# A change to a kernel

A Trainium2 kernel in Tile. Each change is traced through the code before it is run; then its result is given, and at the end why.

## The inputs

From the reference program:

~~~python
D_MODEL = 1024
BATCH = 1
SEQ = 512
DEPTH = 2
N_A_LAYERS = DEPTH // 2
N_B_LAYERS = DEPTH - N_A_LAYERS
D_SSM = D_MODEL
SSM_GROUP = 16
N_GROUPS = D_SSM // SSM_GROUP
STATE = 64
N_HEADS = 16
HEAD_DIM = 64
D_ATT = N_HEADS * HEAD_DIM
D_FF = 2816
CONV_W = 3
Q_BLOCK = 128
EPS = 1e-6
DT_MIN = 1e-3
DT_MAX = 1e-1
kernel_name = "yoco_s5_stickbreaking_convffn"
_drawn_inputs = setup_inputs
def setup_inputs(seed: int = 0) -> dict:
    key = jax.random.key(seed)
    ks = jax.random.split(key, 24)
    f32 = jnp.float32
    nrm = lambda k, shape, s: jax.random.normal(k, shape, f32) * s
    n_idx = jnp.arange(STATE, dtype=f32)
    return {
        "x": jax.random.normal(ks[0], (BATCH, SEQ, D_MODEL), f32),
        "norm_mix": 1.0 + nrm(ks[1], (DEPTH, D_MODEL), 0.02),
        "norm_ffn": 1.0 + nrm(ks[2], (DEPTH, D_MODEL), 0.02),
        "norm_kv": 1.0 + nrm(ks[3], (D_MODEL,), 0.02),
        "norm_final": 1.0 + nrm(ks[4], (D_MODEL,), 0.02),
        "ssm_w_in": nrm(ks[5], (N_A_LAYERS, D_MODEL, D_SSM), D_MODEL ** -0.5),
        "ssm_a_re": -0.5 * jnp.exp(nrm(ks[6], (N_A_LAYERS, N_GROUPS, STATE), 0.05)),
        "ssm_a_im": math.pi * n_idx + nrm(ks[7], (N_A_LAYERS, N_GROUPS, STATE), 0.01),
        "ssm_log_dt": jax.random.uniform(ks[8], (N_A_LAYERS, N_GROUPS), f32,
                                         minval=math.log(DT_MIN), maxval=math.log(DT_MAX)),
        "ssm_b_re": nrm(ks[9], (N_A_LAYERS, N_GROUPS, STATE, SSM_GROUP), (2 * SSM_GROUP) ** -0.5),
        "ssm_b_im": nrm(ks[10], (N_A_LAYERS, N_GROUPS, STATE, SSM_GROUP), (2 * SSM_GROUP) ** -0.5),
        "ssm_c_re": nrm(ks[11], (N_A_LAYERS, N_GROUPS, SSM_GROUP, STATE), (2 * STATE) ** -0.5),
        "ssm_c_im": nrm(ks[12], (N_A_LAYERS, N_GROUPS, SSM_GROUP, STATE), (2 * STATE) ** -0.5),
        "ssm_d": nrm(ks[13], (N_A_LAYERS, N_GROUPS, SSM_GROUP), 1.0),
        "ssm_w_glu": nrm(ks[14], (N_A_LAYERS, D_SSM, 2 * D_MODEL), D_SSM ** -0.5),
        "kv_w": nrm(ks[15], (D_MODEL, 2 * D_ATT), D_MODEL ** -0.5),
        "attn_w_q": nrm(ks[16], (N_B_LAYERS, D_MODEL, D_ATT), D_MODEL ** -0.5),
        "attn_w_o": nrm(ks[17], (N_B_LAYERS, D_ATT, D_MODEL), D_ATT ** -0.5),
        "ffn_w_up": nrm(ks[18], (DEPTH, D_MODEL, 2 * D_FF), D_MODEL ** -0.5),
        "ffn_conv_w": nrm(ks[19], (DEPTH, CONV_W, 1, D_FF), CONV_W ** -0.5),
        "ffn_conv_b": nrm(ks[20], (DEPTH, D_FF), 0.01),
        "ffn_w_down": nrm(ks[21], (DEPTH, D_FF, D_MODEL), D_FF ** -0.5),
    }
def setup_inputs(seed=0):
    import zlib
    import numpy as np
    out = dict(_drawn_inputs(seed))
    spreads = {}
    factors = {'norm_mix': 5.397,
     'norm_ffn': 2.792,
     'norm_kv': 5.365,
     'norm_final': 2.871,
     'ssm_a_re': 8.0,
     'ssm_b_re': 3.203,
     'ssm_b_im': 3.168,
     'ssm_c_re': 3.215,
     'ssm_c_im': 3.161,
     'ffn_conv_b': 8.0}
    for name, (base, spread) in spreads.items():
        noise = np.random.default_rng([zlib.crc32(name.encode()), seed]).standard_normal(out[name].shape)
        drawn = base * np.exp(spread * noise) if base else spread * noise
        out[name] = __import__('jax').numpy.asarray(drawn.astype(out[name].dtype))
    for name, factor in factors.items():
        out[name] = (out[name] * factor).astype(out[name].dtype)
    return out
~~~

## The kernel

This version passes the check below. Parts that the changes do not touch are left out, as marked.

~~~python
from contextlib import ExitStack
import concourse.bass as bass
import concourse.tile as tile
from concourse import mybir
from concourse._compat import with_exitstack
F32 = mybir.dt.float32
F32R = mybir.dt.float32r
I32 = mybir.dt.int32
AF = mybir.ActivationFunctionType
ALU = mybir.AluOpType
MUL, ADD, SUB, MAX, MIN = ALU.mult, ALU.add, ALU.subtract, ALU.max, ALU.min
PSUM = bass.MemoryType.PSUM
DRAM = bass.MemoryType.DRAM
P = 128
S = 512
KT = 8
NH = 16
FT = 22
FF_CHUNKS = ((0, 8), (8, 15), (15, 22))
EPS = 1e-6
AW = 22
TP = {"ta": 10, "tb": 6}
EARLY = 5
MAGIC = 12582912.0
NMIX0, NFFN0, NKV, NMIX1, NFFN1, NFIN = range(6)
def bc(ap, axis, shape):
    return ap.unsqueeze(axis).to_broadcast(shape)
@with_exitstack
def trunk(ctx: ExitStack, tc: tile.TileContext, A, out):
    nc = tc.nc
    V, SC, PE, GP = nc.vector, nc.scalar, nc.tensor, nc.gpsimd
    const = ctx.enter_context(tc.tile_pool(name="const", bufs=1))
    wp = ctx.enter_context(tc.tile_pool(name="wp", bufs=3))
    tp = ctx.enter_context(tc.tile_pool(name="tp", bufs=1))
    sm = ctx.enter_context(tc.tile_pool(name="sm", bufs=2))
    dr = ctx.enter_context(tc.tile_pool(name="dr", bufs=3, space=DRAM))
    cur = {}
    class Work:
        def __init__(self, name, space=None, **bufs):
            self.name, self.space, self.bufs = name, space, bufs
        def __enter__(self):
            kw = {"space": self.space} if self.space else {}
            self.pool = tc.tile_pool(name=self.name, bufs=1, **kw)
            cur["p" if self.space else "w"] = (self.pool.__enter__(), self.bufs)
        def __exit__(self, *a):
            self.pool.__exit__(*a)
    def Banks(name, **bufs):
        return Work(name, PSUM, **bufs)
    def T(name, dt=F32, tag=None):
        if tag in TP:
            return tp.tile([P, S], dt, tag=tag, name=name, bufs=TP[tag])
        pool, bufs = cur["w"]
        return pool.tile([P, S], dt, tag=tag, name=name, bufs=bufs[tag])
    def N(name, tag, bufs):
        return sm.tile([P, S], F32, tag=tag, name=name, bufs=bufs)
    def B(name, tag="b"):
        pool, bufs = cur["p"]
        return pool.tile([P, S], F32, tag=tag, name=name, bufs=bufs[tag])
    def mm(o, lhsT, rhs, start, stop):
        PE.matmul(o, lhsT=lhsT, rhs=rhs, start=start, stop=stop, skip_group_check=True)
    def stt(o, a, s, b, op0, op1, eng=None):
        (eng or V).scalar_tensor_tensor(out=o, in0=a, scalar=s, in1=b, op0=op0, op1=op1)
    def tt(o, a, b, op, eng=None):
        (eng or V).tensor_tensor(out=o, in0=a, in1=b, op=op)
    def ts(o, a, s1, s2=None, op0=MUL, op1=None):
        if s2 is None:
            V.tensor_scalar(out=o, in0=a, scalar1=s1, scalar2=None, op0=op0)
        else:
            V.tensor_scalar(out=o, in0=a, scalar1=s1, scalar2=s2, op0=op0, op1=op1)
    par = const.tile([P, 168], F32, name="par")
    nc.sync.dma_start(out=par, in_=A["par"])
    cst = par[:, 0:48].rearrange("p (i k) -> p i k", i=6)
    x = const.tile([P, KT, S], F32, name="x")
    for k in range(0, KT, 2):
        nc.sync.dma_start(out=x[:, k:k + 2], in_=A["xT"][:, k:k + 2])
    ident = const.tile([P, P], F32, name="ident")
    nc.scalar.dma_start(out=ident, in_=A["ident"])
    ones = const.tile([P, P], F32, name="ones")
    GP.memset(ones, 1.0)
    def gcol(i, k):
        return cst[:, i, k:k + 1]
    def load_split(src, cols, gain=None, name="w", dma=None):
        raw = wp.tile([P, 8 * P], F32, tag="raw", name=name + "r", bufs=3)[:, :cols * P]
        (dma or nc.sync).dma_start(out=raw, in_=src)
        if gain is not None:
            i, ks = gain if isinstance(gain, tuple) else (gain, slice(0, KT))
            g = cst[:, i, ks]
            n = ks.stop - ks.start
            r3 = raw.rearrange("p (k n) -> p k n", k=n)
            tt(r3, r3, bc(g, 2, [P, n, 8 * P // n]), MUL)
        hi = wp.tile([P, 8 * P], F32R, tag="hi", name=name + "h")[:, :cols * P]
        lo = wp.tile([P, 8 * P], F32R, tag="lo", name=name + "l")[:, :cols * P]
        SC.copy(out=hi, in_=raw)
        tt(lo, raw, hi, SUB)
        return hi, lo
    def gemm(bank, w, xs, k0=0, k1=KT):
        hi, lo = w
        for k in range(k0, min(k1, len(xs))):
            xh, xl = xs[k]
            c = slice(k * P, (k + 1) * P)
            mm(bank, hi[:, c], xh, k == 0, False)
            mm(bank, hi[:, c], xl, False, False)
            mm(bank, lo[:, c], xh, False, k == k1 - 1)
    def split_x(k, gain, perm=False):
        xk = x[:, k]
        tag = "ta" if k < 5 else "tb"
        h, l = T("xh", F32R, tag), T("xl", F32R, tag)
        ho, lo_ = h, l
# ... lines 109 to 112 left out
        if gain is None:
            SC.copy(out=ho, in_=xk)
            tt(lo_, xk, ho, SUB)
        else:
            SC.activation(out=ho, in_=xk, func=AF.Copy, scale=gcol(gain, k))
            stt(lo_, xk, gcol(gain, k), ho, MUL, SUB)
        return h, l
    def rstd(b, stag="st"):
        v = sm.tile([P, 4], F32, name="sv")
        ts(v, b[:, 0:4], 1.0 / 1024.0, EPS, MUL, ADD)
        it = sm.tile([P, 4], I32, name="si")
        ts(it, v.bitcast(I32), 1, op0=ALU.logical_shift_right)
        f = sm.tile([P, 4], F32, name="sf")
        V.tensor_copy(out=f, in_=it)
        yi = sm.tile([P, 4], I32, name="sy")
        ts(yi, f, -1.0, 1597463007.0, MUL, ADD)
        r = sm.tile([P, 4], F32, name="sr0")
        V.tensor_copy(out=r, in_=yi.bitcast(F32))
        for n in range(3):
            q = sm.tile([P, 4], F32, name="sq2")
            tt(q, r, r, MUL)
            stt(q, q, -0.5, v, MUL, MUL)
            r2 = sm.tile([P, 4], F32, name=f"sr{n + 1}")
            stt(r2, q, 1.5, r, ADD, MUL)
            r = r2
        dg = N("dg", "sq", 1)
        dg3 = dg.rearrange("p (a c) -> p a c", c=P)
        tt(dg3, bc(ident, 1, [P, 4, P]), bc(r, 2, [P, 4, P]), MUL)
        b2 = B("rbp", stag)
        mm(b2, ones, dg, True, True)
        rb = N("rb", "rb", 1)
        SC.copy(out=rb, in_=b2)
        return rb, r
    class Stat:
        def __init__(self):
            self.acc = None
        def add(self, k):
            sq = N("sq", "sq", 1) if self.acc is not None else N("acc", "acc", 1)
            SC.activation(out=sq, in_=x[:, k], func=AF.Square)
            if self.acc is None:
                self.acc = sq
            else:
                tt(self.acc, self.acc, sq, ADD)
        def finish(self, stag="st"):
            b = B("stat", stag)
            for i in range(4):
                mm(b[:, i:i + 1], self.acc[:, i * P:(i + 1) * P], ones[:, 0:1], True, True)
            return rstd(b, stag)
    def s5(st_next):
        with Banks("s5p", st=1, u=2, kk=1, bt=1, v=1, y=1, yt=1), \
                tc.tile_pool(name="s5", bufs=1) as sp, ExitStack() as wctx:
            def L(name, shape, bufs=None, dt=F32):
                return sp.tile([P] + shape, dt, name=name, **({"bufs": bufs} if bufs else {}))
            ldt, are, aim = par[:, 48:80], par[:, 80:112], par[:, 112:144]
            sd, eye16 = par[:, 144:152], par[:, 152:168]
            nid = L("nid", [P], dt=F32R)
            SC.activation(out=nid, in_=ident, func=AF.Copy, scale=-1.0)
            def T16(name, tag):
                return T(name, tag=tag).rearrange("p (a h) -> p a h", h=16)
            br, bi, ci = T16("br", "p"), T16("bi", "p"), T16("ci", "wv")
            cr = L("cr", [32, 16])
            def v4(t, a=4):
                return t.rearrange("p (a b) -> p a b", a=a)
            u8s, ys = [], []
            xs, sq, bus = [], [], []
            for k in range(KT):
                xg = T("xg", tag="ys")
                SC.activation(out=xg.rearrange("p (j c) -> p j c", j=8),
                              in_=x[:, k].rearrange("p (c j) -> p j c", j=8)[:, ::-1], func=AF.Copy,
                              scale=gcol(NMIX0, k))
                xs.append(xg)
            for k in range(KT):
                t = T("sq", tag="ys")
                SC.activation(out=t, in_=x[:, k], func=AF.Square)
                sq.append(t)
            wis = []
            def w_load(n, q):
                raw = wp.tile([P, 8 * P], F32, tag="raw", name="wi", bufs=3)
                q.dma_start(out=raw, in_=A["w_in"][n])
                wis.append(raw)
            w_load(0, GP)
            w_load(1, nc.sync)
            for t, n in ((br, "b_re"), (bi, "b_im"), (cr, "c_re"), (ci, "c_im")):
                nc.sync.dma_start(out=t, in_=A[n])
            w_load(2, nc.sync)
            def w_in(n):
                if n > 2:
                    w_load(n, GP)
                raw = wis[n]
                bu = B("u", "u")
                for k in range(KT):
                    mm(bu, raw[:, k * P:k * P + P], xs[k], k == 0, k == KT - 1)
                bus.append(bu)
            def u_out(n):
                u = T("u", tag="ta")
                tt(u.rearrange("p (j c) -> p j c", j=8), bus[n].rearrange("p (j c) -> p j c", j=8),
                   rb.rearrange("p (c j) -> p j c", j=8)[:, ::-1], MUL)
                us = dr.tile([8, 16, 8, 64], F32, tag="us", name="us")
                nc.sync.dma_start(out=us.rearrange("j h g c -> (h g) j c"), in_=u.rearrange("p (j c) -> p j c", j=8))
                u8 = T("u8", tag="ta")
                nc.sync.dma_start(out=u8, in_=us.rearrange("j h g c -> (j h) (g c)"))
                u8s.append(u8)
            w_in(0)
            bst = B("stat", "st")
            for k in range(KT):
                for i in range(4):
                    mm(bst[:, i:i + 1], sq[k][:, i * P:(i + 1) * P], ones[:, 0:1], k == 0 and i == 0, k == KT - 1)
            w_in(1)
            rb, _ = rstd(bst)
            u_out(0)
            u_out(1)
            small, blocks = [], []
            def s32(dt=F32):
                i = len(small)
                if i % 16 == 0:
                    blocks.append(T("small", tag=("rv", "xv", "y8")[i // 16]))
                small.append(blocks[-1][:, 32 * (i % 16):32 * (i % 16) + 32])
                return small[i] if dt == F32 else small[i].bitcast(dt)
            def op2(a, b, op):
                o = s32()
                tt(o, a, b, op)
                return o
            zc, k, r, p = s32(), s32(), s32(), s32()
            def exp_acc(z):
# ... lines 237 to 248 left out
                stt(o, p, 1.0, e.bitcast(F32), ADD, MUL)
                return o
            dt = exp_acc(ldt)
            mag = exp_acc(op2(are, dt, MUL))
# ... lines 253 to 278 left out
            ts(sg, sg, -1.0, 1.0, MUL, ADD)
            sq = op2(b0, sg, MUL)
            cq = op2(sg, sq, SUB)
            cosp = op2(op2(cs_, cq, MUL), op2(sn, sq, MUL), SUB)
            sinp = op2(op2(sn, cq, MUL), op2(cs_, sq, MUL), ADD)
            abr, abi = op2(mag, cosp, MUL), op2(mag, sinp, MUL)
            den = op2(op2(are, are, MUL), op2(aim, aim, MUL), ADD)
# ... lines 286 to 294 left out
            def cmul(xr, xi, yr, yi, o_r, o_i, tmp):
                ta, tb = tmp
                tt(ta, xr, yr, MUL)
                tt(tb, xi, yi, MUL)
                tt(o_r, ta, tb, SUB)
                tt(ta, xr, yi, MUL)
                tt(tb, xi, yr, MUL)
                tt(o_i, ta, tb, ADD)
            pwr, pwi, pws = L("pwr", [32, 9]), L("pwi", [32, 9]), L("pws", [32, 9])
            V.memset(pwr[:, :, 0], 1.0)
# ... lines 305 to 308 left out
            for lo, n in ((2, 1), (3, 2), (5, 4)):
                b_ = lo - 1
                sh = [P, 32, n]
                cmul(pwr[:, :, 1:1 + n], pwi[:, :, 1:1 + n],
                     pwr[:, :, b_:b_ + 1].to_broadcast(sh), pwi[:, :, b_:b_ + 1].to_broadcast(sh),
                     pwr[:, :, lo:lo + n], pwi[:, :, lo:lo + n], (pt1[:, :, :n], pt2[:, :, :n]))
            tt(pws, pwr, pwi, ADD)
            sh16 = [P, 32, 16]
            tmpa, tmpb, bbr, bbi = T16("tmpa", "bn"), T16("tmpb", "bn"), T16("bbr", "bt"), T16("bbi", "bt")
            cmul(br, bi, bc(fr, 2, sh16), bc(fi, 2, sh16), bbr, bbi, (tmpa, tmpb))
            bar, bad, bas = L("bar", [32, 16]), L("bad", [32, 16]), L("bas", [32, 16])
            cmul(bbr, bbi, bc(abr, 2, sh16), bc(abi, 2, sh16), bar, tmpb, (tmpa, bas))
            tt(bad, tmpb, bar, SUB)
            tt(bas, tmpb, bar, ADD)
            bdr, bdi = L("bdr", [32, 32]), L("bdi", [32, 32])
            GP.memset(bdr, 0.0)
            GP.memset(bdi, 0.0)
            for g2 in range(2):
                rows, cols = slice(64 * g2, 64 * g2 + 64), slice(g2, 32, 2)
                SC.copy(out=bdr[rows, :, cols], in_=bbr[rows])
                SC.copy(out=bdi[rows, :, cols], in_=bbi[rows])
            cdn, cs2 = L("cdn", [32, 16]), L("cs2", [32, 16])
            tt(cdn, cr, ci, SUB)
            tt(cs2, ci, cr, ADD)
            mg2 = op2(mag, mag, MUL)
            mg4 = op2(mg2, mg2, MUL)
            mg8 = L("mg8", [32])
            tt(mg8, mg4, mg4, MUL)
            rot = L("rot", [9, 2, 32])
            V.tensor_copy(out=rot[:, 0, 0], in_=cosp)
            V.tensor_copy(out=rot[:, 0, 1], in_=sinp)
            ra, rb_ = s32(), s32()
            for i in range(8):
# ... lines 342 to 345 left out
                stt(rot[:, i + 1, 1], er, 2.0, ei, MUL, MUL)
            tb = L("tb", [2, 32, 64])
            V.memset(tb[:, 0, :, 0:1], 1.0)
            V.memset(tb[:, 1, :, 0:1], 0.0)
            sp2 = wctx.enter_context(tc.tile_pool(name="s5w", bufs=2))
            sh8 = [P, 4, 8, 16]
            def v5(t):
                return t.rearrange("p (a e h) -> p a e h", a=4, e=8)
            def rotations(half):
                hp = slice(16 * half, 16 * half + 16)
                tbh = tb[:, :, hp]
                for lv in range(6):
                    n = 1 << lv
                    sh = [P, 2, 16, n]
                    q1, q2 = (wp.tile([P, 8 * P], F32, tag=t, name="tq")
                              .rearrange("p (r q c) -> p r q c", r=2, q=16)[:, :, :, :n] for t in ("hi", "lo"))
                    er, ei = rot[:, 3 + lv, 0], rot[:, 3 + lv, 1]
                    for q_, e_ in ((q1, er), (q2, ei)):
                        if lv < 5:
                            tt(q_, tbh[:, :, :, :n], e_[:, hp].unsqueeze(1).unsqueeze(3).to_broadcast(sh), MUL)
                        else:
                            for i in range(16):
                                SC.activation(out=q_[:, :, i], in_=tbh[:, :, i, :n], func=AF.Copy,
                                              scale=e_[:, 16 * half + i:16 * half + i + 1])
                    tt(tbh[:, 0, :, n:2 * n], q1[:, 0], q2[:, 1], SUB)
                    tt(tbh[:, 1, :, n:2 * n], q1[:, 1], q2[:, 0], ADD)
            unit = {}
            def operators(n):
                pr = slice(4 * n, 4 * n + 4)
                cmr, cmn = T("cmr", tag="tb"), T("cmn", tag="tb")
                k1, k2 = T("k1", tag="k"), T("k2", tag="k")
                tt(v5(k1), bc(cr[:, pr], 2, sh8), bc(pws[:, pr, 0:8], 3, sh8), MUL)
                tt(v5(k2), bc(cs2[:, pr], 2, sh8), bc(pwi[:, pr, 0:8], 3, sh8), MUL)
                tt(cmr, k1, k2, SUB)
                k3 = T("k3", tag="k")
                tt(v5(k3), bc(cdn[:, pr], 2, sh8), bc(pwr[:, pr, 0:8], 3, sh8), MUL)
                tt(cmn, k3, k1, SUB)
                bk = B("kk", "kk")
                for q in range(4):
                    o = bk[32 * q:32 * q + 32, 0:128]
                    mm(o, bdr[:, 4 * n + q], v4(cmr)[:, q], True, False)
                    mm(o, bdi[:, 4 * n + q], v4(cmn)[:, q], False, True)
                kx = sp2.tile([P, 240], F32, name="kx", bufs=1)
                GP.memset(kx[:, 0:112], 0.0)
                SC.copy(out=kx[:, 112:240], in_=bk[:, 0:128])
                stt(kx[:, 112:128], eye16, sd[:, n:n + 1], kx[:, 112:128], MUL, ADD)
                ksc = dr.tile([4, 8, 16, 2, 128], F32, tag="ks", name="ks")
                for q in range(4):
                    k0 = kx[32 * q:32 * q + 32, 0:128]
                    win = bass.AP(k0.tensor, k0.offset, [list(k0.ap[0]), [16, 8], [1, 128]])
                    nc.sync.dma_start(out=ksc[q].rearrange("i h g c -> (h g) i c"), in_=win)
                mt8 = sp2.tile([P, 8, 128], F32, name="m8")
                nc.sync.dma_start(out=mt8.rearrange("p (q g) c -> p q (g c)", q=4),
                                  in_=ksc.rearrange("q i h g c -> (i h) q (g c)"))
                bnr, bni = T("bnr", tag="bn"), T("bni", tag="bn")
                k1, k2, k3 = (T("k", tag="k") for _ in range(3))
                tt(v5(k1), bc(bar[:, pr], 2, sh8), bc(pws[:, pr, 0:8], 3, sh8), MUL)
                tt(v5(k2), bc(bas[:, pr], 2, sh8), bc(pwi[:, pr, 0:8], 3, sh8), MUL)
                tt(bnr, k1, k2, SUB)
                tt(v5(k3), bc(bad[:, pr], 2, sh8), bc(pwr[:, pr, 0:8], 3, sh8), MUL)
                tt(bni, k3, k1, ADD)
                bts = []
                for b_ in (bnr, bni):
                    pb = B("bt", "bt")
                    for q in range(4):
                        PE.transpose(v4(pb)[:, q], v4(b_)[:, q], ident)
                    bt = T("bts", tag="bt")
                    SC.copy(out=bt, in_=pb)
                    bts.append(bt)
                unit[n] = cmr, cmn, mt8, bts
            def states(n):
                pr = slice(4 * n, 4 * n + 4)
                u83 = v4(u8s[n], 8)
                bts = unit[n][3]
                vb = B("v", "v")
                vb4 = vb.rearrange("p (r q c) -> p r q c", r=2, q=4)
                for ri in range(2):
                    for q in range(4):
                        for g2 in range(2):
                            mm(vb4[64 * g2:64 * g2 + 64, ri, q],
                               v4(bts[ri])[:, q, 64 * g2:64 * g2 + 64], u83[:, 2 * q + g2], True, True)
                tc_, ts_ = tb[:, 0, pr].rearrange("p q c -> p (q c)"), tb[:, 1, pr].rearrange("p q c -> p (q c)")
                sh2 = [P, 2, 256]
                p1, p2 = T("p1", tag="p"), T("p2", tag="p")
                a1, a2 = v4(p1, 2), v4(p2, 2)
                tt(a1, v4(vb, 2), bc(tc_, 1, sh2), MUL)
                tt(a2, v4(vb, 2), bc(ts_, 1, sh2), MUL)
                wv = T("wv", tag="wv")
                tt(wv[:, 0:256], a1[:, 0], a2[:, 1], ADD)
                tt(wv[:, 256:512], a1[:, 1], a2[:, 0], SUB)
                rv = T("rv", tag="rv")
                m_ = sp2.tile([P, 256], F32, name="mt", bufs=1)
                m4 = v4(m_)
                GP.tensor_copy(out=m4, in_=bc(mg8[:, pr], 2, [P, 4, 64]))
                GP.memset(m4[:, :, 0:1].rearrange("p q o -> p (q o)"), 0.0)
                for ri in range(2):
                    c = slice(256 * ri, 256 * ri + 256)
                    V.tensor_tensor_scan(out=rv[:, c], data0=m_, data1=wv[:, c], initial=0.0, op0=MUL, op1=ADD)
                p1, p2 = T("p1", tag="p"), T("p2", tag="p")
                a1, a2 = v4(p1, 2), v4(p2, 2)
                tt(a1, v4(rv, 2), bc(tc_, 1, sh2), MUL)
                tt(a2, v4(rv, 2), bc(ts_, 1, sh2), MUL)
                xv = T("xv", tag="xv")
                xv4 = xv.rearrange("p (r q c) -> p r q c", r=2, q=4)
                GP.memset(xv4[:, :, :, 0:1].rearrange("p r q o -> p (r q) o"), 0.0)
                r1 = p1.rearrange("p (r q c) -> p r q c", r=2, q=4)
                r2_ = p2.rearrange("p (r q c) -> p r q c", r=2, q=4)
                tt(xv4[:, 0, :, 1:64], r1[:, 0, :, 0:63], r2_[:, 1, :, 0:63], SUB)
                tt(xv4[:, 1, :, 1:64], r1[:, 1, :, 0:63], r2_[:, 0, :, 0:63], ADD)
                unit[n] += (xv4,)
            def outputs(n):
                u83 = v4(u8s[n], 8)
                cmr, cmn, mt8, _, xv4 = unit.pop(n)
                yb = B("y", "y")
                yb3 = v4(yb)
                for q in range(4):
                    for g2 in range(2):
                        mm(yb3[64 * g2:64 * g2 + 64, q], u83[:, 2 * q + g2], mt8[:, 2 * q + g2], q == 0, False)
                for q in range(4):
                    for ri, cm in ((0, cmr), (1, cmn)):
                        for g2 in range(2):
                            rows = slice(64 * g2, 64 * g2 + 64)
                            mm(yb3[rows, q], xv4[rows, ri, q], v4(cm)[rows, q], False, ri == 1)
                y8 = T("y8", tag="y8")
                SC.activation(out=y8.rearrange("p (j q h) -> p q j h", q=4, j=8),
                              in_=yb.rearrange("p (q j h) -> p q j h", q=4, j=8), func=AF.Gelu_apprx_tanh)
                yt = B("yt", "yt")
                yt3 = v4(yt, 8)
                for j in range(8):
                    for g2 in range(2):
                        rows = slice(64 * g2, 64 * g2 + 64)
                        mm(yt3[rows, j], y8[rows, 64 * j:64 * j + 64], ident[rows, rows], j == 0, False)
                yh, yl = T("yh", F32R, "ys"), T("yl", F32R, "ys")
                SC.copy(out=yh, in_=yt)
                mm(yt, nid, yh, False, False)
                SC.copy(out=yl, in_=yt)
                ys.append((yh, yl))
            tags = ("u", "u", "st", "kk", "bt", "v", "y", "yt")
            halves = []
            def glu(i, k0, k1):
                if k0 == 0:
                    halves.append((load_split(A["w_glu"][i // 2, i % 2], 8, name="wv", dma=GP),
                                   B("gl", tags[i % 8])))
                w, b = halves[i]
                gemm(b, w, ys, k0=k0, k1=k1)
            operators(0)
            w_in(2)
            u_out(2)
            rotations(0)
            operators(1)
            for n in range(KT):
                states(n)
                outputs(n)
                if n + 3 < KT:
                    w_in(n + 3)
                    u_out(n + 3)
                if n == 1:
                    rotations(1)
                if n + 2 < KT:
                    operators(n + 2)
                if n == EARLY:
                    for i in range(3):
                        glu(i, 0, n)
                elif n > EARLY:
                    for i in range(3):
                        glu(i, n - 1, n)
            for n in range(KT):
                for i in (2 * n, 2 * n + 1):
                    if i < 3:
                        glu(i, KT - 1, KT)
                    else:
                        glu(i, 0, KT)
                bv, bg = halves[2 * n][1], halves[2 * n + 1][1]
                sg = T("sg", tag="k")
                SC.activation(out=sg, in_=bg, func=AF.Sigmoid)
                tt(sg, bv, sg, MUL)
                xn = x[:, n].rearrange("p (c j) -> p j c", j=8)
                tt(xn, xn, sg.rearrange("p (j c) -> p j c", j=8), ADD)
                st_next(n)
    def ffn(layer, prev, st_next):
        with Work(f"ff{layer}", a=24, g=2, acc=2, s=2, u=3), Banks(f"ffp{layer}", b=7, st=1):
            rb, _ = prev.st.finish()
            ffn_body(layer, prev.xs, rb, st_next)
    def ffn_body(layer, xs, rb, st_next):
        cw = const.tile([P, FT, 4], F32, name=f"cw{layer}")
        nc.scalar.dma_start(out=cw, in_=A["conv"][layer])
        for ci, (f0, f1) in enumerate(FF_CHUNKS):
            acts = []
            for f in range(f0, f1):
                wg = load_split(A["w_up"][layer, f, 0], 8, name="wg")
                bg = B("fg")
                gemm(bg, wg, xs)
                wu = load_split(A["w_up"][layer, f, 1], 8, name="wu")
                bu = B("fu")
                gemm(bu, wu, xs)
                g = T("g", tag="g")
                tt(g, bg, rb, MUL)
                acc = T("acc", tag="acc")
                SC.activation(out=acc, in_=g, func=AF.Identity, scale=cw[:, f, 2:3], bias=cw[:, f, 3:4])
                stt(acc[:, 1:], g[:, :S - 1], cw[:, f, 1:2], acc[:, 1:], MUL, ADD)
                stt(acc[:, 2:], g[:, :S - 2], cw[:, f, 0:1], acc[:, 2:], MUL, ADD)
                s = T("s", tag="s")
                SC.activation(out=s, in_=acc, func=AF.Silu)
                u = T("u", tag="u")
                tt(u, bu, rb, MUL)
                tt(u, u, s, MUL)
                ah, al = T("ah", F32R, "a"), T("al", F32R, "a")
                SC.copy(out=ah, in_=u)
                tt(al, u, ah, SUB)
                acts.append((ah, al))
            for n in range(KT):
                w = load_split(A["w_dn"][layer, n][:, f0 * P:f1 * P], f1 - f0, name="wd")
                bd = B("fd")
                gemm(bd, w, acts)
                tt(x[:, n], x[:, n], bd, ADD)
                if ci == len(FF_CHUNKS) - 1:
                    st_next(n)
    def attention(prev, st_next):
        with Work("att", aw=24, o=8, kq=10, kv=2), Banks("atp", z=6, d=2):
            rb, rtok = prev.st.finish("d")
            attention_body(prev.xs, rb, rtok, st_next)
    def attention_body(xs, rb, rtok, st_next):
        with tc.tile_pool(name="at", bufs=1) as ap:
            tri = ap.tile([P, P], F32R, name="tri")
            onr = ap.tile([P, P], F32R, name="onr")
            idr = ap.tile([P, P], F32R, name="idr")
            mkr = ap.tile([P, 2 * P], F32R, name="mkr")
            for t, n, wd in ((tri, "ntri", P), (onr, "nones", P), (idr, "ident", P), (mkr, "mask", 2 * P)):
                raw = T("cr", tag="kv")
                nc.scalar.dma_start(out=raw[:, 0:wd], in_=A[n])
                V.tensor_copy(out=t, in_=raw[:, 0:wd])
            lnexp = tc.keep_in_program_order(SC.preload_act_table_set("natural_log_exp_and_others"))
            def W2(name, dt=F32):
                return T(name, dt, "aw")
            def proj_kq(pair):
                kq[pair] = []
                for nm, gain, sc in (("w_k", NKV, 1.0), ("w_q", NMIX1, 0.125)):
                    w = load_split(A[nm][pair], 8, gain=gain, name=nm)
                    b = B(nm, "d")
                    gemm(b, w, xs, k1=4)
                    yield
                    gemm(b, w, xs, k0=4)
                    t = T("kq", tag="kv")
                    stt(t, b, sc, rb, MUL, MUL)
                    h, l = T("kqh", F32R, "kq"), T("kql", F32R, "kq")
                    SC.copy(out=h, in_=t)
                    tt(l, t, h, SUB)
                    kq[pair].append((h, l))
                    yield
            def proj_v(quad):
                ws = [load_split(A["w_v"][quad, i], 8, name="w_v",
                                 gain=(NKV, slice(4 * i, 4 * i + 4))) for i in range(2)]
                vv = vvs[quad] = ap.tile([P, 4, 4, P], F32R, tag="vv", name="vv", bufs=2)
                for half in range(2):
                    b = B("v", "d")
                    for a in range(2):
                        i = 2 * half + a
                        c = slice(i * P, i * P + P)
                        o = b[:, 256 * a:256 * a + 256]
                        for k, (xh, xl) in enumerate(xs):
# ... lines 606 to 628 left out
                def __init__(self, pair, e, ot):
                    self.pair, self.e, self.ot = pair, e, ot
                    self.rows = slice(64 * e, 64 * e + 64)
                def at(self, kb, skip=0):
                    i, c0 = place[kb]
                    return self.z[i][:, c0 + skip * P:c0 + width[kb]]
# ... lines 635 to 666 left out
                def cumulate(self):
                    for i, (wd, kbs) in enumerate(banks):
                        for l in self.L[i]:
                            mm(self.z[i][:, :wd], tri, l[:, :wd], False, False)
                            for kb in kbs:
                                c0 = place[kb][1]
                                src = l[:, c0:c0 + width[kb]]
                                for k0 in range(kb):
                                    mm(self.at(k0, kb - k0), onr, src, False, False)
                def weights(self):
                    self.w = []
                    for z, (wd, _) in zip(self.z, banks):
                        w, wh, wl = W2("w"), W2("wh", F32R), W2("wl", F32R)
                        with tc.issue_after(lnexp.ins):
                            SC.activation(out=wh[:, :wd], in_=z[:, :wd], func=AF.Exp)
                            SC.activation(out=w[:, :wd], in_=z[:, :wd], func=AF.Exp)
                        tt(wl[:, :wd], w[:, :wd], wh[:, :wd], SUB)
                        self.w.append((wh, wl))
# ... lines 685 to 699 left out
            def out_proj(n, k0, k1):
                if k0 == 0:
                    wos[n] = load_split(A["w_o"][n], 8, name="wo"), B("wo", "z" if n else "d")
                w, b = wos[n]
                gemm(b, w, osp, k0=k0, k1=k1)
# ... lines 705 to 720 left out
            def split_o(k):
                oh, ol = W2("oh", F32R), W2("ol", F32R)
                SC.copy(out=oh, in_=os_[k])
                tt(ol, os_[k], oh, SUB)
                osp.append((oh, ol))
# ... lines 726 to 733 left out
            def head(i):
                if i % 2 == 0:
                    os_.append(T("o", tag="o"))
                return Head(i // 2, i % 2, os_[-1])
# ... lines 738 to 761 left out
    class Next:
        def __init__(self, gain, split=True):
            self.st, self.gain, self.xs, self.split = Stat(), gain, [], split
        def __call__(self, n):
            self.st.add(n)
            if self.split:
                self.xs.append(split_x(n, self.gain))
# ... lines 769 to 790 left out
def _arrays(i):
    import numpy as np
    def units(w):
        k, n = w.shape
        return w.reshape(k // P, P, n // P, P).transpose(2, 1, 0, 3).reshape(n // P, P, k)
    def perm(n):
        return np.arange(n).reshape(8, 4, 2, 16).transpose(0, 2, 1, 3).reshape(-1)
    def states(a):
        return a.reshape(32, 2, 64, -1).transpose(1, 2, 0, 3).reshape(P, 32, -1)
    g = np.stack([i["norm_mix"][0], i["norm_ffn"][0], i["norm_kv"], i["norm_mix"][1], i["norm_ffn"][1], i["norm_final"]])
# ... lines 801 to 812 left out
    eye16 = np.tile(np.repeat(np.eye(16, dtype=np.float32), 2, axis=0), (4, 1))
# ... lines 814 to 818 left out
    a["mask"] = np.tile(np.tril(np.ones((P, P), np.float32)) * np.float32(-1e30), (1, 2))
# ... lines 820 to 829 left out
def kernel(**inputs):
# ... lines 831 to 835 left out
    for name, a in _arrays({k: _np.asarray(v) for k, v in inputs.items()}).items():
        arrays[f"in_{name}"] = a
        aps[name] = nc.dram_tensor(f"in_{name}", a.shape, mybir.dt.from_np(a.dtype), kind="ExternalInput").ap()
    out = nc.dram_tensor("out_y", (P, KT, S), F32, kind="ExternalOutput").ap()
# ... lines 840 to 845 left out
~~~

## The check

Each version is built for the chip and then run in the instruction-level simulator with its race detector on. The run must end, and the outputs must be finite and agree with the reference within bounds. A version can fail by a data race, a semaphore race, a deadlock, NaN or inf, wrong values, a read of memory that it has not written, or a refusal by the build. The simulator fills memory that was never written with NaN and refuses most reads of bytes that still belong to an earlier tile. Tile gives a tile its slot at its first write; tiles of one tag take their slots in the order in which the code first writes them, while other ready work may be reordered; a deadlock over slots is found when the kernel is built.

## Change 1, to the kernel above

~~~diff
--- before.py
+++ after.py
@@ -8,6 +8,7 @@
 I32 = mybir.dt.int32
 AF = mybir.ActivationFunctionType
 ALU = mybir.AluOpType
+E = mybir.EngineType
 MUL, ADD, SUB, MAX, MIN = ALU.mult, ALU.add, ALU.subtract, ALU.max, ALU.min
 PSUM = bass.MemoryType.PSUM
 DRAM = bass.MemoryType.DRAM
@@ -20,7 +21,7 @@
 EPS = 1e-6
 AW = 22
 TP = {"ta": 10, "tb": 6}
-EARLY = 5
+PRE = (3, 8, 8, 4, 4, 4)
 MAGIC = 12582912.0
 NMIX0, NFFN0, NKV, NMIX1, NFFN1, NFIN = range(6)
 def bc(ap, axis, shape):
@@ -163,6 +164,8 @@
                 tc.tile_pool(name="s5", bufs=1) as sp, ExitStack() as wctx:
             def L(name, shape, bufs=None, dt=F32):
                 return sp.tile([P] + shape, dt, name=name, **({"bufs": bufs} if bufs else {}))
+            order = ExitStack()
+            order.enter_context(tc.manual_schedule(engines={E.PE, E.DVE, E.Activation}))
             ldt, are, aim = par[:, 48:80], par[:, 80:112], par[:, 112:144]
             sd, eye16 = par[:, 144:152], par[:, 152:168]
             nid = L("nid", [P], dt=F32R)
@@ -176,15 +179,15 @@
             u8s, ys = [], []
             xs, sq, bus = [], [], []
             for k in range(KT):
+                t = T("sq", tag="ys")
+                SC.activation(out=t, in_=x[:, k], func=AF.Square)
+                sq.append(t)
+            for k in range(KT):
                 xg = T("xg", tag="ys")
                 SC.activation(out=xg.rearrange("p (j c) -> p j c", j=8),
                               in_=x[:, k].rearrange("p (c j) -> p j c", j=8)[:, ::-1], func=AF.Copy,
                               scale=gcol(NMIX0, k))
                 xs.append(xg)
-            for k in range(KT):
-                t = T("sq", tag="ys")
-                SC.activation(out=t, in_=x[:, k], func=AF.Square)
-                sq.append(t)
             wis = []
             def w_load(n, q):
                 raw = wp.tile([P, 8 * P], F32, tag="raw", name="wi", bufs=3)
@@ -195,14 +198,30 @@
             for t, n in ((br, "b_re"), (bi, "b_im"), (cr, "c_re"), (ci, "c_im")):
                 nc.sync.dma_start(out=t, in_=A[n])
             w_load(2, nc.sync)
-            def w_in(n):
-                if n > 2:
-                    w_load(n, GP)
-                raw = wis[n]
-                bu = B("u", "u")
-                for k in range(KT):
-                    mm(bu, raw[:, k * P:k * P + P], xs[k], k == 0, k == KT - 1)
-                bus.append(bu)
+            def steps():
+                for n in range(KT):
+                    if n > 2:
+                        w_load(n, GP)
+                    while len(u8s) < n - 1:
+                        yield
+                    bu = B("u", "u")
+                    for k in range(KT):
+                        mm(bu, wis[n][:, k * P:k * P + P], xs[k], k == 0, k == KT - 1)
+                        if k == KT - 1:
+                            bus.append(bu)
+                        yield
+                for k in range(KT - 1):
+                    while len(ys) <= k or len(u8s) < KT:
+                        yield
+                    for i in range(3):
+                        glu(i, k, k + 1)
+                        yield
+                while True:
+                    yield
+            def fill(n):
+                for _ in range(n):
+                    next(pe)
+            pe = steps()
             def u_out(n):
                 u = T("u", tag="ta")
                 tt(u.rearrange("p (j c) -> p j c", j=8), bus[n].rearrange("p (j c) -> p j c", j=8),
@@ -212,15 +231,14 @@
                 u8 = T("u8", tag="ta")
                 nc.sync.dma_start(out=u8, in_=us.rearrange("j h g c -> (j h) (g c)"))
                 u8s.append(u8)
-            w_in(0)
+            def evac():
+                while len(u8s) < len(bus):
+                    u_out(len(u8s))
             bst = B("stat", "st")
             for k in range(KT):
                 for i in range(4):
                     mm(bst[:, i:i + 1], sq[k][:, i * P:(i + 1) * P], ones[:, 0:1], k == 0 and i == 0, k == KT - 1)
-            w_in(1)
-            rb, _ = rstd(bst)
-            u_out(0)
-            u_out(1)
+            fill(PRE[0])
             small, blocks = [], []
             def s32(dt=F32):
                 i = len(small)
@@ -313,6 +331,8 @@
                      pwr[:, :, b_:b_ + 1].to_broadcast(sh), pwi[:, :, b_:b_ + 1].to_broadcast(sh),
                      pwr[:, :, lo:lo + n], pwi[:, :, lo:lo + n], (pt1[:, :, :n], pt2[:, :, :n]))
             tt(pws, pwr, pwi, ADD)
+            rb, _ = rstd(bst)
+            fill(PRE[1])
             sh16 = [P, 32, 16]
             tmpa, tmpb, bbr, bbi = T16("tmpa", "bn"), T16("tmpb", "bn"), T16("bbr", "bt"), T16("bbi", "bt")
             cmul(br, bi, bc(fr, 2, sh16), bc(fi, 2, sh16), bbr, bbi, (tmpa, tmpb))
@@ -327,6 +347,7 @@
                 rows, cols = slice(64 * g2, 64 * g2 + 64), slice(g2, 32, 2)
                 SC.copy(out=bdr[rows, :, cols], in_=bbr[rows])
                 SC.copy(out=bdi[rows, :, cols], in_=bbi[rows])
+            evac()
             cdn, cs2 = L("cdn", [32, 16]), L("cs2", [32, 16])
             tt(cdn, cr, ci, SUB)
             tt(cs2, ci, cr, ADD)
@@ -370,7 +391,7 @@
                     tt(tbh[:, 0, :, n:2 * n], q1[:, 0], q2[:, 1], SUB)
                     tt(tbh[:, 1, :, n:2 * n], q1[:, 1], q2[:, 0], ADD)
             unit = {}
-            def operators(n):
+            def op_c(n):
                 pr = slice(4 * n, 4 * n + 4)
                 cmr, cmn = T("cmr", tag="tb"), T("cmn", tag="tb")
                 k1, k2 = T("k1", tag="k"), T("k2", tag="k")
@@ -380,6 +401,9 @@
                 k3 = T("k3", tag="k")
                 tt(v5(k3), bc(cdn[:, pr], 2, sh8), bc(pwr[:, pr, 0:8], 3, sh8), MUL)
                 tt(cmn, k3, k1, SUB)
+                unit[n] = [cmr, cmn]
+            def kk(n):
+                cmr, cmn = unit[n]
                 bk = B("kk", "kk")
                 for q in range(4):
                     o = bk[32 * q:32 * q + 32, 0:128]
@@ -397,6 +421,9 @@
                 mt8 = sp2.tile([P, 8, 128], F32, name="m8")
                 nc.sync.dma_start(out=mt8.rearrange("p (q g) c -> p q (g c)", q=4),
                                   in_=ksc.rearrange("q i h g c -> (i h) q (g c)"))
+                unit[n].append(mt8)
+            def op_b(n):
+                pr = slice(4 * n, 4 * n + 4)
                 bnr, bni = T("bnr", tag="bn"), T("bni", tag="bn")
                 k1, k2, k3 = (T("k", tag="k") for _ in range(3))
                 tt(v5(k1), bc(bar[:, pr], 2, sh8), bc(pws[:, pr, 0:8], 3, sh8), MUL)
@@ -404,17 +431,18 @@
                 tt(bnr, k1, k2, SUB)
                 tt(v5(k3), bc(bad[:, pr], 2, sh8), bc(pwr[:, pr, 0:8], 3, sh8), MUL)
                 tt(bni, k3, k1, ADD)
+                unit[n].append((bnr, bni))
+            def bt_(n):
                 bts = []
-                for b_ in (bnr, bni):
+                for b_ in unit[n].pop():
                     pb = B("bt", "bt")
                     for q in range(4):
                         PE.transpose(v4(pb)[:, q], v4(b_)[:, q], ident)
                     bt = T("bts", tag="bt")
                     SC.copy(out=bt, in_=pb)
                     bts.append(bt)
-                unit[n] = cmr, cmn, mt8, bts
-            def states(n):
-                pr = slice(4 * n, 4 * n + 4)
+                unit[n].append(bts)
+            def v_(n):
                 u83 = v4(u8s[n], 8)
                 bts = unit[n][3]
                 vb = B("v", "v")
@@ -424,6 +452,14 @@
                         for g2 in range(2):
                             mm(vb4[64 * g2:64 * g2 + 64, ri, q],
                                v4(bts[ri])[:, q, 64 * g2:64 * g2 + 64], u83[:, 2 * q + g2], True, True)
+                unit[n][3] = vb
+            def rot_in(n):
+                pr = slice(4 * n, 4 * n + 4)
+                vb = unit[n][3]
+                m_ = sp2.tile([P, 256], F32, name="mt", bufs=1)
+                m4 = v4(m_)
+                SC.copy(out=m4, in_=bc(mg8[:, pr], 2, [P, 4, 64]))
+                GP.memset(m4[:, :, 0:1].rearrange("p q o -> p (q o)"), 0.0)
                 tc_, ts_ = tb[:, 0, pr].rearrange("p q c -> p (q c)"), tb[:, 1, pr].rearrange("p q c -> p (q c)")
                 sh2 = [P, 2, 256]
                 p1, p2 = T("p1", tag="p"), T("p2", tag="p")
@@ -433,11 +469,13 @@
                 wv = T("wv", tag="wv")
                 tt(wv[:, 0:256], a1[:, 0], a2[:, 1], ADD)
                 tt(wv[:, 256:512], a1[:, 1], a2[:, 0], SUB)
+                unit[n][3] = wv, m_
+            def scan(n):
+                pr = slice(4 * n, 4 * n + 4)
+                tc_, ts_ = tb[:, 0, pr].rearrange("p q c -> p (q c)"), tb[:, 1, pr].rearrange("p q c -> p (q c)")
+                sh2 = [P, 2, 256]
+                wv, m_ = unit[n][3]
                 rv = T("rv", tag="rv")
-                m_ = sp2.tile([P, 256], F32, name="mt", bufs=1)
-                m4 = v4(m_)
-                GP.tensor_copy(out=m4, in_=bc(mg8[:, pr], 2, [P, 4, 64]))
-                GP.memset(m4[:, :, 0:1].rearrange("p q o -> p (q o)"), 0.0)
                 for ri in range(2):
                     c = slice(256 * ri, 256 * ri + 256)
                     V.tensor_tensor_scan(out=rv[:, c], data0=m_, data1=wv[:, c], initial=0.0, op0=MUL, op1=ADD)
@@ -452,15 +490,19 @@
                 r2_ = p2.rearrange("p (r q c) -> p r q c", r=2, q=4)
                 tt(xv4[:, 0, :, 1:64], r1[:, 0, :, 0:63], r2_[:, 1, :, 0:63], SUB)
                 tt(xv4[:, 1, :, 1:64], r1[:, 1, :, 0:63], r2_[:, 0, :, 0:63], ADD)
-                unit[n] += (xv4,)
-            def outputs(n):
+                unit[n][3] = xv4
+            def y_in(n):
                 u83 = v4(u8s[n], 8)
-                cmr, cmn, mt8, _, xv4 = unit.pop(n)
+                mt8 = unit[n][2]
                 yb = B("y", "y")
                 yb3 = v4(yb)
                 for q in range(4):
                     for g2 in range(2):
                         mm(yb3[64 * g2:64 * g2 + 64, q], u83[:, 2 * q + g2], mt8[:, 2 * q + g2], q == 0, False)
+                unit[n].append(yb)
+            def y_state(n):
+                cmr, cmn, _, xv4, yb = unit.pop(n)
+                yb3 = v4(yb)
                 for q in range(4):
                     for ri, cm in ((0, cmr), (1, cmn)):
                         for g2 in range(2):
@@ -469,6 +511,8 @@
                 y8 = T("y8", tag="y8")
                 SC.activation(out=y8.rearrange("p (j q h) -> p q j h", q=4, j=8),
                               in_=yb.rearrange("p (q j h) -> p q j h", q=4, j=8), func=AF.Gelu_apprx_tanh)
+                return y8
+            def y_turn(y8):
                 yt = B("yt", "yt")
                 yt3 = v4(yt, 8)
                 for j in range(8):
@@ -477,6 +521,8 @@
                         mm(yt3[rows, j], y8[rows, 64 * j:64 * j + 64], ident[rows, rows], j == 0, False)
                 yh, yl = T("yh", F32R, "ys"), T("yl", F32R, "ys")
                 SC.copy(out=yh, in_=yt)
+                return yt, yh, yl
+            def y_low(yt, yh, yl):
                 mm(yt, nid, yh, False, False)
                 SC.copy(out=yl, in_=yt)
                 ys.append((yh, yl))
@@ -488,27 +534,49 @@
                                    B("gl", tags[i % 8])))
                 w, b = halves[i]
                 gemm(b, w, ys, k0=k0, k1=k1)
-            operators(0)
-            w_in(2)
-            u_out(2)
+            op_c(0)
+            fill(PRE[2])
+            evac()
+            kk(0)
+            op_b(0)
+            fill(PRE[3])
+            bt_(0)
             rotations(0)
-            operators(1)
+            evac()
+            v_(0)
+            op_c(1)
+            fill(PRE[4])
+            kk(1)
+            op_b(1)
+            fill(PRE[5])
+            bt_(1)
+            evac()
             for n in range(KT):
-                states(n)
-                outputs(n)
-                if n + 3 < KT:
-                    w_in(n + 3)
-                    u_out(n + 3)
+                more = n + 2 < KT
+                rot_in(n)
+                fill(2)
+                y_in(n)
+                scan(n)
+                fill(2)
+                y8 = y_state(n)
+                if n + 1 < KT:
+                    v_(n + 1)
+                if more:
+                    op_c(n + 2)
+                fill(1)
+                yy = y_turn(y8)
+                if more:
+                    kk(n + 2)
+                y_low(*yy)
+                fill(1)
+                if more:
+                    op_b(n + 2)
+                    bt_(n + 2)
+                evac()
                 if n == 1:
                     rotations(1)
-                if n + 2 < KT:
-                    operators(n + 2)
-                if n == EARLY:
-                    for i in range(3):
-                        glu(i, 0, n)
-                elif n > EARLY:
-                    for i in range(3):
-                        glu(i, n - 1, n)
+            fill(32)
+            order.close()
             for n in range(KT):
                 for i in (2 * n, 2 * n + 1):
                     if i < 3:
~~~

### Trace

1. Hunks in the diff's order.
- `E = mybir.EngineType`; `EARLY` gives way to `PRE = (3, 8, 8, 4, 4, 4)`.
- `tc.manual_schedule(engines={E.PE, E.DVE, E.Activation})` is entered in `s5`.
- `sq` tiles are written before `xg`; both have tag `ys`.
- `w_in` becomes the generator `steps()`, which also issues the early `glu`; `fill(n)` advances it. It touches bank tag `u`, and `raw`.
- `evac()` calls `u_out` for each finished `bus`; `rstd(bst)` moves after `pws`.
- `operators` splits into `op_c`, `kk`, `op_b`, `bt_`; `states` into `v_`, `rot_in`, `scan`; `outputs` into `y_in`, `y_state`, `y_turn`, `y_low`. `unit[n]` becomes a list.
- `m_` is filled by `SC.copy` instead of `GP.tensor_copy`.
- The main loop is reordered; `fill(32)` and `order.close()` follow it.

2. Effect of the manual order. PE, DVE and Activation now run in code order, so a wait on something issued later on the same engine, or on something that itself waits for work queued behind the waiting instruction, would be a cycle. It is therefore enough that each slot reuse is released by earlier code. The steps below check this.

3. Counting `fill`. One `next` issues one `mm` of a group.
- PRE[0]=3: n=0, k 0..2. PRE[1]=8: n=0 k 3..7, n=1 k 0..2 (total 11). `evac` gives u8s=1.
- PRE[2]=8: n=1 k 3..7, then n=2 needs `len(u8s) >= 1`, true; k 0..2 (19). `evac` gives u8s=2.
- PRE[3]=4: n=2 k 3..6 (23). The `evac` after `rotations(0)` finds nothing; `v_(0)` uses `u8s[0]`, present.
- PRE[4]=4: n=2 k 7, then `w_load(3)`, u8s>=2 true, k 0..2 (27). PRE[5]=4: k 3..6 (31). `evac` gives u8s=3.
The generator never spins here.

4. Main loop, six `next` calls per trip.
- n=0: 32 ends group 3; group 4 needs u8s>=3, true; ends at 37; u8s=4.
- n=1: group 4 ends at 40; group 5 needs 4, true; ends at 43; u8s=5.
- n=2: group 5 ends at 48; group 6 needs 5, true; 49; u8s=6.
- n=3: 55, group 6 lacks k=7; `evac` does nothing.
- n=4: 56 ends group 6; group 7 needs 6, true; 61 at the end; u8s=7.
- n=5: 64 falls in the second `fill(2)`; the rest spin; `evac` gives u8s=8.
`v_(n + 1)` reads `u8s[n + 1]`: at n=4 index 5 with length 6, at n=5 index 6 with length 7, at n=6 index 7 with length 8. No index error.

5. Could the two `u` banks cycle? Group n is allowed only when n-1 `u_out` calls were issued, so the bank of group n-2 has its DVE read already in code order. The condition `while len(u8s) < n - 1` closes it. For `raw` (3 slots), `w_load(n)` reuses the slot of group n-3, whose eight matmuls were all issued.

6. The tag `ys`. The buffer count is at a call in a left-out line; the sixteen `yh`/`yl` live together for `glu`, so at least 16. The eight `sq` are released by the `bst` matmuls, and serve `yh`, `yl` of n=0..3. At n=4, `y_turn(4)` and `y_low(4)` need one `xg` slot each. Is group 7 far enough? By the `fill(1)` before it the total is 60, so group 7 has issued k 0..3, the last reads of `xg[0..3]`. Only two are needed. `y_low(4)` needs nothing later. At n=5 all are free. The cycle that threatened here (PE `mm(yt, nid, yh)` ahead of the remaining group 7 reads) does not form.

7. Indices of `unit[n]`. `op_c`: two entries, unpacked by `kk` before it appends `mt8` at 2. `op_b` appends at 3, `bt_` pops it and appends `bts` at 3. `v_` sets 3 to `vb`, `rot_in` to `(wv, m_)`. `y_in` appends `yb` at 4, `scan` sets 3 to `xv4`; `y_state` pops five entries in the matching order. Names agree: `op_b`, `rot_in` and `scan` each define `pr`.

8. Single banks under in-order PE.
- `kk`: the ACT copy to `kx` of the previous unit precedes in code.
- `bt`: the second transpose group waits for the ACT copy of the first, which comes before it.
- `v`: `v_(n + 1)` follows `rot_in(n)`, which holds both reads of `vb`.
- `y`: `y_in(n)` follows the Gelu of `y_state(n-1)`. `yt`: `y_turn(n)` follows `y_low(n-1)`.
- `st`: `rstd` reads `bst` in its first `ts` before `b2` is written; bst stays held across the small arithmetic, with no other `st` user.

9. Accumulation bits. `y_in` now stands several PE instructions before the state matmuls. The Trainium skill's PSUM page says that `first_mm` clears only the bank it writes, in the quadrants written. The inserted `u` and `gl` groups lie in other banks, and the `yb` start at q==0 precedes q 1..3. Partial sums survive. `glu` in single-k pieces passes stop=True each time; that page says `last_mm` behaves as 0x0, and start is set only at k==0.

10. SBUF tags.
- `tb` (6): `op_c(n + 2)` follows `y_state(n)`, so three units at two tiles each fit.
- `ta` (10): eight `u8` never coexist with all `u`; `y_in` releases each in order.
- `m8` (2): `kk(n + 2)` follows `y_in(n)`.
- `bts`: `bt_(1)` follows `v_(0)`, `bt_(n + 2)` follows `v_(n + 1)`.
- `bn`: `op_b(1)` follows `bt_(0)`.
- `rv`, `xv`, `y8` reuse the blocks of `s32`; their last printed readers (`mg8`, `rot`, `bbr`, `bar`) precede `scan(0)`, and `rotations` reads `rot`, not the blocks.

11. The new ACT copy. `SC.copy(out=m4, in_=bc(mg8...))` takes an SBUF fp32 input with a zero step in the last dim; ScalarE reads and writes SBUF. `m_` has one buffer; the slot wait is on `scan(n-1)`, earlier on DVE. The GP memset of column 0 overlaps the copy and so is a tracked write after it, before the scan. The mask zeros are right.

12. Rotations. `rotations(0)` precedes `rot_in(0)`; `rotations(1)` runs at n=1, before `rot_in(4)` needs the second half. Its `hi`/`lo` tiles are freed before `glu` takes them.

13. Early `glu`. At n=6 the first `fill(2)` has u8s=8 and ys=6, so `glu(0,0,1)`, `glu(1,0,1)` start; `u` banks were emptied by `evac`, `st` by the `rb` copy. Trips 6 and 7 issue twelve calls, k 0..3. `fill(32)` issues the nine for k 4..6, then spins in `while True`. The final loop adds k=7 for i<3. All eight k are summed once. Three weight sets fill `hi`/`lo` exactly; i=3 comes after `glu(0, 7, 8)`, which releases one.

14. `rb` is assigned before the first `evac`, and stays live until `u_out(7)`. The reassignment of `sq` comes after `bst`. Whether a left-out line uses `EARLY` or how `manual_schedule` behaves is not shown, and no fault is inferred from it.

15. Weighing. No reused slot waits on later in-order work, and the arithmetic is the same. The riskiest access is `yh` at n=4 in an `xg` slot, closed by the `fill` counts that put group 7's k 0..3 ahead of `y_turn(4)`. The forecast is that the version passes, with a slot deadlock as the main residual risk.

Verdict before the run: it passes the check (chance of passing: 83 in 100).

### Result

The version passed the check.

## Why change 1 passed

A near version deadlocked:

~~~text
DeadlockException: Deadlock detected!
Tile xv_1790 (needed by I-1791, InstMemset from kernel.py::486) is waiting for a slot of tag 'xv' (without tag= or offset=, a tile's tag is its name) of pool 's5t' (bufs=1); all of that tag's slots are held by xv_1685.
Tile gl_1567 (needed by I-1568, InstMatmult from kernel.py::61) is waiting for a slot of tag 'u' of pool 's5p' (bufs=2); all of that tag's slots are held by gl_1512, u_1330.
Tile wvr_1957 (needed by I-1958, InstDMACopy from kernel.py::85) is waiting for a slot of tag 'raw' of pool 'wp' (bufs=3); all of that tag's slots are held by wvr_1613, wvr_1884, wvr_1926.
[cut]
~~~

From that version to this one:

~~~diff
--- before.py
+++ after.py
@@ -203,4 +203,6 @@
                     if n > 2:
                         w_load(n, GP)
+                    while len(u8s) < n - 1:
+                        yield
                     bu = B("u", "u")
                     for k in range(KT):
@@ -210,5 +212,5 @@
                         yield
                 for k in range(KT - 1):
-                    while len(ys) <= k:
+                    while len(ys) <= k or len(u8s) < KT:
                         yield
                     for i in range(3):
~~~

The place that could most easily have broken is the start of the early `glu`, whose i=0 and i=1 take bank tag `u` (two buffers). `while len(ys) <= k or len(u8s) < KT` keeps it right. At n=5 the 64th `fill` call ends group 7, while `u_out(7)` comes only in that trip's `evac()`; calls 65 to 67 spin, and `glu` starts at n=6 with eight `u8`.

The near version tested only `len(ys) <= k`, and `ys` already had five entries. Call 65 was `glu(0, 0, 1)`, call 66 `glu(1, 0, 1)`. The message agrees: `gl_1567` needs tag `u`, held by `gl_1512` and `u_1330`, likely group 7. PE in code order stops there, ahead of `y_turn(5)` and `kk(7)`. The DVE `stt(kx[:, 112:128], ...)` of `kk(7)` waits through the ACT copy on those matmuls, and `u_out(7)` stands behind it on DVE: a cycle. The waits for `xv_1790` and `wvr_1957` are likely downstream. The rule comes from the code's manual order and the message's slot waits. The other added line, `while len(u8s) < n - 1`, is never true at these counts.

On a chip. No chip run of this version is shown, and a pass in the simulator leaves that open.

The trace in hindsight. The forecast was right. Steps 4 and 13 decided it: "the rest spin" in trip 5, then `glu` at n=6 with "u8s=8". Recounted, calls end at 31 before the loop and at 37, 43, 49, 55, 61 and 67 after trips 0 to 5. Step 13 did not quote `or len(u8s) < KT`, and step 15 ranked the `ys` slots as riskiest, whereas the near version broke on `u`. Step 6 rested on an assumed count of at least 16, at a left-out call; step 14 left `manual_schedule` open. The pass settles both doubts for this build.

To carry over. When engines are pinned to code order and filler matmuls borrow a bank tag, count the calls and check that the bank's last reader is issued before the filler, not behind an instruction that waits on later PE work.
